# A change to a kernel

A Trainium2 kernel in raw Bass. Each change is traced through the code before it is run; then its result is given, and at the end why.

## The inputs

From the reference program:

~~~python
D_MODEL = 1024
BATCH = 1
SEQ = 512
DEPTH = 2
A_HEADS = 8
HEAD_DIM = 64
A_WIDTH = A_HEADS * HEAD_DIM
IDX_HEADS = 4
IDX_DIM = 64
TOPK_MAX = 256
Q_BLOCK = 128
ATTN_SCALE = HEAD_DIM ** -0.5
IDX_SCALE = (IDX_DIM ** -0.5) * (IDX_HEADS ** -0.5)
ROPE_THETA = 500000.0
ROT_DIM = HEAD_DIM // 4
B_HEADS = 4
B_DK = 32
B_DV = 64
B_KWIDTH = B_HEADS * B_DK
B_VWIDTH = B_HEADS * B_DV
GATE_RANK = 16
GATE_TAU = 16.0
CHUNK = 64
POOL_WINDOWS = (2, 4, 8, 16)
C_GROUPS = 4
C_GROUP_DIM = 64
C_WIDTH = C_GROUPS * C_GROUP_DIM
MIX_WIDTH = A_WIDTH + B_VWIDTH + C_WIDTH
SPLIT_SIZES = (
    A_WIDTH, A_WIDTH, A_WIDTH,
    IDX_HEADS * IDX_DIM, IDX_DIM, IDX_HEADS,
    B_KWIDTH, B_KWIDTH, B_VWIDTH, B_VWIDTH,
    GATE_RANK,
    C_WIDTH,
)
IN_WIDTH = sum(SPLIT_SIZES)
D_FF = 2816
CONV_WIDTH = 3
EPS = 1e-6
DEPTH_2 = 4
GRID_W = 64
CTX_LEN = 256
N_MIXERS = 3
MIX_WIDTH_2 = D_MODEL
A_HEADS_2 = 16
A_KV_HEADS = 4
A_GROUP = A_HEADS_2 // A_KV_HEADS
WIN_H = 8
WIN_W = 16
def setup_inputs(seed=0):
    out = dict(first_inputs(seed))
    for name, value in second_inputs(seed + 1).items():
        if name != "x":
            out[name + "_2"] = value
    return out
def setup_inputs(seed=0):
    import zlib
    import numpy as np
    out = dict(_drawn_inputs(seed))
    spreads = {}
    factors = {'b_gate': 8.0,
     'gla_norm_g': 5.83,
     'conv_b': 6.623,
     'final_norm_g': 2.865,
     'norm_g_2': 8.0,
     'ada_b_2': 7.922,
     'a_q_g_2': 8.0,
     'a_k_g_2': 8.0,
     'b_q_g_2': 8.0,
     'b_k_g_2': 8.0,
     'b_rpb_2': 8.0,
     'c_q_g_2': 8.0,
     'c_k_g_2': 8.0,
     'c_lam_q1_2': 64.0,
     'c_lam_k1_2': 64.0,
     'c_lam_q2_2': 7.657,
     'c_lam_k2_2': 8.0,
     'c_subln_g_2': 8.0}
    for name, (base, spread) in spreads.items():
        noise = np.random.default_rng([zlib.crc32(name.encode()), seed]).standard_normal(out[name].shape)
        drawn = base * np.exp(spread * noise) if base else spread * noise
        out[name] = __import__('jax').numpy.asarray(drawn.astype(out[name].dtype))
    for name, factor in factors.items():
        out[name] = (out[name] * factor).astype(out[name].dtype)
    return out
~~~

## The kernel

This version passes the check below. Parts that the changes do not touch are left out, as marked.

~~~python
from contextlib import ExitStack, contextmanager
import numpy as np
import concourse.bass as bass
from concourse import mybir
ALU = mybir.AluOpType
ACT = mybir.ActivationFunctionType
AX_X = mybir.AxisListType.X
F32 = mybir.dt.float32
F32R = mybir.dt.float32r
I32 = mybir.dt.int32
ds = bass.ds
P = 128
D = 1024
KD = D // P
S = 512
CTX = 256
N = S + CTX
# ... lines 18 to 36 left out
SWAPS = 4
# ... lines 38 to 43 left out
Q_WGU = Q_CB + FC
Q_POOL = Q_WGU + P
Q_ALL = Q_POOL + 2 * P
NEAR = 2 * P
# ... lines 48 to 54 stand in the diff
CONTEXT_GOES_ON = [i < LAYERS - 1 for i in range(LAYERS)]
LAMBDA_INIT = [0.8 - 0.6 * float(np.exp(-0.3 * i)) for i in range(LAYERS)]
NT = N // P
PAIRS2 = 8
K_TILES = [2, 8, 8]
GRID, ROWS = 64, S // 64
R_ADA, R_G, R_QG, R_KG, R_SUB, R_ALL = np.cumsum([0, 24, 8, 1, 1, 1]).tolist()
# ... lines 62 to 64 left out
    sems = [nc.alloc_semaphore(name=f"{name}_{at}") for name in names]
# ... lines 66 to 69 left out
def sbuf(nc, mem, name, shape, dtype=F32):
    return mem.enter_context(nc.sbuf_tensor(f"{name}_{nc.next_id()}", shape, dtype))
# ... lines 72 to 89 left out
LOADED = [f"loaded{i}" for i in range(RING)]
# ... lines 91 to 98 left out
def split_low(nc, pool, M, WS, pos, count, high, split, after=lambda j: None):
    after(0)
    for j in range(1, count):
        pool.wait_ge(high, j)
        nc.gpsimd.tensor_tensor(WS[j % 2][:, 1, :], M.W[:, (pos + j) % RING, :], WS[j % 2][:, 0, :],
                                ALU.subtract).then_inc(split, 1)
# ... lines 105 to 107 left out
def head_low(nc, M, slot):
    return nc.gpsimd.tensor_tensor(M.head[:, 1, :], M.W[:, slot % RING, :], M.head[:, 0, :], ALU.subtract)
def split_product(pe, out, a, b, start, stop):
    for n, (i, j) in enumerate(((0, 0), (0, 1), (1, 0))):
        last = pe.matmul(out, a(i), b(j), start=start and n == 0, stop=stop and n == 2)
    return last
def keep_running(pe, M, n, bank):
    for _ in range(n):
        pe.matmul(M.ps[:, bank, 256:512], M.const[:, C_ID:C_ID + P], M.const[:, 0:2 * P], start=True, stop=True)
def segments(n):
    return [(c, min(c + 512, n)) for c in range(0, n, 512)]
class SquareSum:
    SEMS = "squared", "squares_added", "summed", "rooted", "inverted"
    def __init__(self, nc, M, n, sq, added, sems):
        self.nc, self.M, self.n, self.sq, self.added = nc, M, n, sq, added
# ... lines 123 to 136 left out
    def sum_and_spread(self, pe):
        summed, rooted, inverted = self.ends
# ... lines 139 to 143 left out
        pe.wait_ge(inverted, 1)
        spread_root(pe, self.M, self.n)
    def root(self, act):
        summed, rooted, inverted = self.ends
        act.wait_ge(summed, 1)
        column_root(self.nc, self.M, self.n).then_inc(rooted, 1)
    def invert(self, dve):
        summed, rooted, inverted = self.ends
        dve.wait_ge(rooted, 1)
        self.nc.vector.reciprocal(self.M.rstd[:, 0:self.n // P], self.M.rstd[:, 0:self.n // P]).then_inc(inverted, 1)
def column_sums(pe, M, squares, bank, start, stop):
    for m in range(squares.shape[1] // P):
        last = pe.matmul(M.ps[:, bank + m, 0:1], squares[:, m * P:(m + 1) * P], M.const[:, C_ONE:C_ONE + 1],
# ... lines 157 to 161 left out
def spread_root(pe, M, n):
    for m in range(n // P):
        last = pe.matmul(root_columns(M, n)[:, m * P:(m + 1) * P], M.rstd[:, m:m + 1].broadcast_to([P, P]),
                         M.const[:, C_ID:C_ID + P], start=True, stop=True)
    return last
def root_columns(M, n):
    return M.ps[:, 7, 0:n] if n <= 512 else M.ps[:, 6:8, :].rearrange("p b n -> p (b n)")[:, 0:n]
def by_columns(ap):
    return ap.rearrange("p (r c) -> p c r", c=GRID)
def between_blocks(nc, M, ctx, pars, params2, const2, const2_dram):
# ... lines 172 to 186 stand in the diff
                sp.wait_ge(pars_loaded, 32)
                sp.wait_ge(moved, 16 * KD)
            @block.scalar
            def _(act):
                for k in range(KD):
# ... lines 192 to 195 left out
                    for c in range(2 * (k - 3), 2 * (k - 2)) if 3 <= k < 7 else ():
                        nc.scalar.activation(ctx_squares[:, c, :], M.xT[:, c, S:N], ACT.Square
                                             ).then_inc(ctx_squared, 1)
                act.wait_ge(added, 1)
                column_root(nc, M, N).then_inc(rooted, 1)
            @block.gpsimd
            def _(pool):
                def pair(x, k, done, summed):
                    pool.wait_ge(done, k + 2)
                    nc.gpsimd.tensor_tensor(x[:, k, :], x[:, k, :], x[:, k + 1, :], ALU.add).then_inc(summed, 1)
                for k in range(0, KD, 2):
                    pair(squares, k, squared, paired)
# ... lines 208 to 213 stand in the diff
                    pe.wait_ge(paired, i + 1)
                    last = column_sums(pe, M, squares[:, 2 * i, :], 0, i == 0, i == KD // 2 - 1)
                    for c in range(2 * (i - 2), 2 * (i - 1)) if i >= 2 else ():
                        pe.wait_ge(ctx_paired, c + 1)
                        last = column_sums(pe, M, ctx_squares[:, 2 * c, :], QT, c == 0, c == KD // 2 - 1)
                last.then_inc(added, 1)
                pe.wait_ge(inverted, 1)
                spread_root(pe, M, N)
            @block.vector
            def _(dve):
# ... lines 224 to 228 left out
                dve.wait_ge(pars_loaded, 32)
                nc.vector.tensor_scalar(pars[:, :, R_QG], pars[:, :, R_QG], HEAD ** -0.5, None, ALU.mult)
                modulate(nc, M, pars, 0, Chain(dve, vector_step))
                dve.wait_ge(rooted, 1)
                nc.vector.reciprocal(M.rstd[:], M.rstd[:]).then_inc(inverted, 1)
class NormedInput:
    SEMS = "scaled", "shifted", "input_high", "low_even", "low_odd"
    def __init__(self, nc, M, n, gains, shifts, h, sems):
        self.nc, self.M, self.n, self.gains, self.shifts, self.h = nc, M, n, gains, shifts, h
# ... lines 238 to 254 left out
    def make_low(self, engine, api, k):
        engine.wait_ge(self.high, k + 1)
        api.tensor_tensor(self.M.hs[:, 1, k, :self.n], self.h[:, k % 4, :self.n], self.M.hs[:, 0, k, :self.n],
                          ALU.subtract).then_inc(self.low[k % 2], 1)
# ... lines 259 to 267 left out
def start(nc, M, stream, x, const, const1, final_g, cond, positions, params):
# ... lines 269 to 273 left out
    with ExitStack() as mem:
# ... lines 275 to 277 left out
        with stage(nc, "head_split", "pos_loaded", "const_loaded", "cond_loaded", "ones_loaded", "rest_loaded", "vector_step",
                   "reduced", "squared", "eps_set", "paired", "summed", "rooted", "inverted",
                   *[f"x{i}_loaded" for i in range(4)]) as (block, sems):
            head_split, *sems = sems
            pos_loaded, const_loaded, cond_loaded, ones_loaded, rest_loaded, vector_step, reduced, squared = sems[:8]
            eps_set, paired, summed, rooted, inverted = sems[8:13]
            x_loaded = sems[13:]
            @block.sync
            def _(sp):
                for i in range(4):
                    sp.dma_start(M.xT[:, 2 * i:2 * i + 2, 0:S], x[:, 2 * i:2 * i + 2, :]).then_inc(x_loaded[i], 16)
                    if i == 0:
                        sp.dma_start(pos[:], positions.broadcast_to([P, S])).then_inc(pos_loaded, 16)
                        sp.dma_start(M.const1[:], const1).then_inc(const_loaded, 16)
                        sp.dma_start(M.const[:], const).then_inc(ones_loaded, 16)
# ... lines 293 to 299 left out
            def _(pe):
                pe.wait_ge(ones_loaded, 16)
# ... lines 302 to 304 left out
                for i, k in enumerate(range(KD // 2, KD, 2)):
# ... lines 306 to 308 left out
                pe.wait_ge(inverted, 1)
# ... lines 310 to 321 left out
            def _(dve):
                step = Chain(dve, vector_step)
# ... lines 324 to 328 left out
                step(nc.vector.tensor_scalar(turns[:], turns[:], magic, None, ALU.subtract))
# ... lines 330 to 337 left out
                dve.wait_ge(rooted, 1)
                nc.vector.reciprocal(M.rstd[:, 0:QT], M.rstd[:, 0:QT]).then_inc(inverted, 1)
            @block.scalar
            def _(act):
# ... lines 342 to 352 left out
                column_root(nc, M, S).then_inc(rooted, 1)
# ... lines 354 to 357 left out
def in_projection(nc, M, stream, first, pos, h):
# ... lines 359 to 362 left out
    with ExitStack() as mem:
# ... lines 364 to 372 left out
        with stage(nc, *LOADED, "high", "split", "multiplied", "evicted", "gates_copied", "act_copied", "cos_part",
                   "sin_part", "lead_cos", "turned", "logits_done", "relu_done", "relu_used", "wi_scaled", "scored",
                   "causal", "first_mask", "vector_step", *[f"swapped{i}" for i in range(SWAPS)],
                   "gate_done", "gate_biased", "log_step", "log_done", "decay_step", "eb_done", "kd_done", "kd_turned",
                   *NormedInput.SEMS
# ... lines 378 to 380 left out
            logits_done, relu_done, relu_used, wi_scaled, scored, causal, first_mask, vector_step = sems[10:18]
# ... lines 382 to 428 left out
            def _(pe):
# ... lines 430 to 436 left out
                def logits(m):
                    for u, (um, hd) in enumerate(units):
# ... lines 439 to 459 left out
                for n, t in enumerate(LATER_TILES):
# ... lines 461 to 476 left out
                for m in range(QT):
                    last = pe.transpose(M.ps[:, 3, m * P:(m + 1) * P], kd[:, m * P:(m + 1) * P],
                                        M.const[:, C_ID:C_ID + P])
# ... lines 480 to 537 left out
            def _(dve):
                def turn(n):
                    part, x = swap[:, n % SWAPS, :], M.prj[:, turned_tiles[n], :]
                    swap_landed(dve, n)
                    nc.vector.tensor_tensor(part, part, M.sin[:], ALU.mult).then_inc(sin_part, 1)
# ... lines 543 to 548 left out
                    nc.vector.tensor_tensor(x, x, part, ALU.add).then_inc(turned, 1)
# ... lines 550 to 556 left out
                for u, (m, hd) in enumerate(units):
                    dve.wait_ge(relu_done, u + 1)
                    n = (m + 1) * P
                    if hd == 0:
                        ins = nc.vector.tensor_scalar(score[:, m, 0:n], relu[:, u % 2, 0:n], wi[:, m, 0:1],
                                                      None, ALU.mult)
                    else:
                        ins = nc.vector.scalar_tensor_tensor(score[:, m, 0:n], relu[:, u % 2, 0:n],
                                                             wi[:, m, hd:hd + 1], score[:, m, 0:n],
                                                             ALU.mult, ALU.add)
                    ins.then_inc(relu_used, 1)
# ... lines 568 to 575 left out
                def steps(instruction_of):
                    nonlocal done
                    for m in tiles:
                        if done >= QT - 1:
                            dve.wait_ge(vector_step, done - QT + 2)
                        instruction_of(m).then_inc(vector_step, 1)
# ... lines 582 to 617 left out
                nc.vector.tensor_tensor(subs(soft[:]), last, subs(decay[:]), ALU.subtract).then_inc(decay_step, 1)
# ... lines 619 to 624 left out
def linear_stage(nc, M, stream, first, pos, n, consume, scratch=None, source=None, KC=KD,
                 out=None, next_par=None):
    slots = KD * KC // KD
    with nc.sbuf_tensor(f"WS_{nc.next_id()}", [P, 2, SLOT], F32R) as odd, stage(
            nc, *LOADED, "high", "split", "multiplied", "tile_taken", "source_high", "source_split",
            "stored", "par_loaded", *SquareSum.SEMS) as (block, sems):
# ... lines 631 to 694 left out
        def _(dve):
            if source is not None:
                for k in range(KC):
                    dve.wait_ge(source_high, k + 1)
                    nc.vector.tensor_tensor(M.hs[:, 1, k, 0:n], source[:, k, 0:n], M.hs[:, 0, k, 0:n],
                                            ALU.subtract).then_inc(source_split, 1)
# ... lines 701 to 709 left out
class Modulation:
    SEMS = (*LOADED, "row_done", "row_copied", "columns_done")
    def __init__(self, nc, M, row, index, stream, first, pos, sems, banks, columns):
        self.nc, self.M, self.index, self.stream, self.first, self.pos = nc, M, index, stream, first, pos
        self.loaded, (self.row_done, self.row_copied, self.columns_done) = sems[:RING], sems[RING:]
        self.banks, self.columns = banks, columns
        self.row = row
# ... lines 717 to 769 left out
class FarFactors:
    SEMS = "far_cleared", "far_diff", "far_exped", "far_done"
    def __init__(self, nc, M, mem):
        self.nc, self.M = nc, M
# ... lines 774 to 778 left out
    def differences(self, pool):
# ... lines 780 to 786 left out
        for a in range(1, BLOCKS):
            g.tensor_tensor(self.keys[:, a - 1, :, 0:a * R], ends[:, :, a - 1:a].broadcast_to([P, NSUB, a * R]),
                            decay[:, :, 0:a * R], ALU.subtract).then_inc(self.far_diff, 1)
# ... lines 790 to 806 left out
class MixedIn:
    SEMS = (*Modulation.SEMS, "pool_step", "pooled", "mixed", "mix_taken", *FarFactors.SEMS)
# ... lines 809 to 811 left out
        self.nc, self.M, self.far = nc, M, far
        self.modulation_at = index, stream, first, pos
        sb = lambda name, shape: sbuf(nc, mem, name, shape)
        self.row = sb("row", [P, 3 * D])
        self.u, self.v, self.w = sb("u", [P, 2, 16 + S]), sb("v", [P, 2, 16 + S]), sb("w", [P, 2, S])
    def use(self, sems):
        n = len(Modulation.SEMS)
        self.modulation = Modulation(self.nc, self.M, self.row, *self.modulation_at, sems[:n], (5,),
# ... lines 820 to 862 left out
    def __init__(self, nc, M, mem, n_queries, n_keys, q_tile, q_scale, k_tile, band=None):
        self.nc, self.n_keys, self.scale, self.band = nc, n_keys, q_scale, band
# ... lines 865 to 909 left out
class FirstRows:
    SEMS = "queries_high", "queries_low", "keys_high", "keys_low", "band_loaded", "windowed", "fronts_copied"
    def __init__(self, operands, q_cols, k_cols):
        self.o, self.band, self.q_cols, self.k_cols = operands, operands.band, q_cols, k_cols
# ... lines 914 to 941 left out
        for hd in range(2):
# ... lines 943 to 984 left out
def difference_attention(nc, M, W, operands, v_col, out, gate, minus):
# ... lines 986 to 991 left out
    with ExitStack() as mem:
# ... lines 993 to 1001 left out
        with stage(nc, "scored", "maxed", "exped", "inverted", "weight_known", "combined", "turned",
# ... lines 1003 to 1069 left out
            def _(act):
                for x in range(X + 6):
                    if 4 <= x < X + 4:
                        p, m = works[x - 4][1:3]
                        act.wait_ge(weighted, x - 3)
                        act.wait_ge(inverted, x - 3)
# ... lines 1076 to 1112 left out
            def _(dve):
                for x in range(X + 8):
                    if 1 <= x <= X:
                        y = x - 1
                        dve.wait_ge(exped, 2 * y + 2)
                        nc.vector.reciprocal(inv[:, 2 * y:2 * y + 2], total[:, 2 * y:2 * y + 2]).then_inc(inverted, 1)
                        dve.wait_ge(inverted, y + 1)
# ... lines 1120 to 1149 left out
        pairs = max(p for p, *_ in groups) + 1
        order = {(p, m): x for x, (_, p, m, *_) in enumerate(works)}
        per_pair = len(order) // pairs
        widths = per_pair * P
        with stage(nc, "vector_step", "mean_done", "rooted", "factor_done", "act_scaled", "dve_scaled", "out_turned",
                   "gated") as (block, sems):
            vector_step, mean_done, rooted, factor_done, act_scaled, dve_scaled, out_turned, gated = sems
# ... lines 1157 to 1159 left out
            def _(act):
                act.wait_ge(mean_done, 1)
                nc.scalar.activation(c1[:], c1[:], ACT.Sqrt).then_inc(rooted, 1)
                act.wait_ge(factor_done, 1)
                for p in range(pairs):
                    for t in range(half):
                        o = M.prj[:, p, t * P:(t + 1) * P]
                        ins = nc.scalar.activation(o, o, ACT.Copy, scale=column(p, t))
                    ins.then_inc(act_scaled, 1)
# ... lines 1169 to 1180 left out
            def _(dve):
# ... lines 1182 to 1190 left out
                dve.wait_ge(rooted, 1)
# ... lines 1192 to 1194 left out
                for q in range(pairs + 2):
                    if q < pairs:
                        for t in range(half, per_pair):
                            o = M.prj[:, q, t * P:(t + 1) * P]
                            ins = nc.vector.tensor_scalar(o, o, column(q, t), None, ALU.mult)
                        ins.then_inc(dve_scaled, 1)
# ... lines 1201 to 1205 left out
                    nc.vector.scalar_tensor_tensor(
                        out[:, p, 0:widths], M.ps[:, b:b + 2, :].rearrange("p b n -> p (b n)")[:, 0:widths], gate[1],
                        M.prj[:, gate[0] + p, 0:widths], ALU.mult, ALU.mult).then_inc(gated, 1)
# ... lines 1209 to 1212 left out
def attention_by_keys(nc, M, W, operands, v_col, out, gate=None, bias=None, side=None):
# ... lines 1214 to 1223 left out
    with ExitStack() as mem:
# ... lines 1225 to 1228 left out
        with stage(nc, "scored", "biased", "maxed", "exped", "inverted", "turned", "turn_copied",
                   "dve_turn_copied", "weighted", "gate_applied", "gated", "queries_high", "queries_low", "keys_high",
                   "keys_low", "band0_loaded", "band1_loaded", "windowed", "fronts_copied", *(side.SEMS if side else ())) as (block, sems):
# ... lines 1232 to 1270 left out
            def _(pe):
                for x in range(X + 2):
# ... lines 1273 to 1300 left out
                    if x >= 2:
# ... lines 1302 to 1314 left out
                        pe.wait_ge(inverted, y + 1)
# ... lines 1316 to 1362 left out
            def _(dve):
                def invert(y):
                    dve.wait_ge(exped, 2 * y + 2)
                    nc.vector.reciprocal(inv[:, 2 * y:2 * y + 2], total[:, 2 * y:2 * y + 2]).then_inc(inverted, 1)
                for x in range(X + 3):
                    if 1 <= x < X and not W.double(x):
                        invert(x - 1)
                    if x >= 3:
                        p, m = works[x - 3][1:3]
                        dve.wait_ge(weighted, x - 2)
                        for c, t, n in pieces(m):
                            dst, summed = out[:, p, t:t + n], M.ps[:, 7, c:c + n]
                            if gate is None:
                                ins = nc.vector.tensor_copy(dst, summed)
                            else:
                                ins = nc.vector.tensor_tensor(dst, summed, M.prj[:, gate[0] + p, t:t + n], ALU.mult)
                        ins.then_inc(gate_applied, 1)
                        dve.wait_ge(gate_applied, x - 2)
                        for c, t, n in pieces(m):
                            ins = nc.vector.tensor_tensor(out[:, p, t:t + n], out[:, p, t:t + n],
                                                          M.ps[:, 7, P + c:P + c + n], ALU.mult)
                        ins.then_inc(gated, 1)
# ... lines 1385 to 1420 left out
def gated_linear_attention(nc, M, far, index, stream, first, pos):
# ... lines 1422 to 1427 left out
    with ExitStack() as mem:
        sb = lambda name, shape: sbuf(nc, mem, name, shape)
        pair = sb("pair", [P, BLOCKS, R, NSUB, R])
        sums, after, fade = sb("sums", [P, S]), sb("after", [P, B_DV, NSUB]), sb("fade", [P, B_DV, NSUB])
        gained = sb("gained", [P, B_DV, NSUB])
        att = sb("att", [P, QT, B_H, P])
        row = sb("row", [P, 3 * D])
        sq, heads, rstd = sb("sq_o", [P, 2, S]), sb("heads", [P, 2, S]), sb("rstd_o", [P, 2, QT, 2])
        with stage(nc, "added", "gained_copied", "faded", "scanned", "cleared", "diff", "clamped", "exped", "times_k", "times_q",
                   "summed", "sums_copied", "att_summed", "att_copied", "out_done", "act_copied", "dve_copied", "squared",
                   "square_sum", "rooted", "inverted", "spread", "gated", "head_split",
                   *Modulation.SEMS) as (block_program, sems):
# ... lines 1440 to 1442 left out
            modulation = Modulation(nc, M, row, index, stream, first, pos, sems[24:], (6, 7), M.ps[:, 5, 0:6 * KD])
# ... lines 1444 to 1447 left out
            def _(pe):
# ... lines 1449 to 1527 left out
                pe.wait_ge(inverted, 1)
# ... lines 1529 to 1545 left out
            def _(act):
                rows = lambda g: modulation.copy_rows(act, range(g, g + 1))
# ... lines 1548 to 1580 left out
                nc.scalar.activation(rstd[:].rearrange("p i m x -> p (i m x)"), M.ps[:, 4, 0:4 * QT], ACT.Sqrt,
                                     bias=M.eps[:, 0:1], scale=1.0 / B_DV).then_inc(rooted, 1)
# ... lines 1583 to 1586 left out
            def _(dve):
# ... lines 1588 to 1593 left out
                for a in range(BLOCKS):
                    for i0, i1, n in wedges:
                        v.tensor_tensor(pair[:, a, i0:i1, :, 0:n], j_side(decay[:], a, i0, i1, n),
                                        i_side(decay[:], a, i0, i1, n), ALU.subtract).then_inc(diff, 1)
# ... lines 1598 to 1613 left out
                causal = const1[:, F_CAUS:F_CAUS + P].unsqueeze(1).broadcast_to([P, B_H, P])
# ... lines 1615 to 1625 left out
                dve.wait_ge(rooted, 1)
                v.reciprocal(rstd[:].rearrange("p i m x -> p (i m x)"), rstd[:].rearrange("p i m x -> p (i m x)")
                             ).then_inc(inverted, 1)
# ... lines 1629 to 1633 left out
def feed_forward(nc, M, stream, first, pos, gains, glu, consume, next_par):
    par = M.par
    with ExitStack() as mem:
# ... lines 1637 to 1641 left out
        with stage(nc, *LOADED, "high", "split", "multiplied", "a_copied", "tap", "silu_done", "b_taken",
                   "cleared", "glu_high", "glu_split", "tile_taken", "par_loaded", *NormedInput.SEMS,
                   *SquareSum.SEMS) as (block, sems):
# ... lines 1645 to 1648 left out
            squares = SquareSum(nc, M, S, cg[:, 0:2, :], cg[:, 2, :], sems[RING + 12 + len(NormedInput.SEMS):])
# ... lines 1650 to 1728 left out
            def _(dve):
# ... lines 1730 to 1735 left out
                for f in range(FC + 2):
                    if f >= 2:
                        dve.wait_ge(glu_high, f - 1)
                        nc.vector.tensor_tensor(glu[:, 1, f - 2, :], g[:, f % 2, :], glu[:, 0, f - 2, :],
                                                ALU.subtract).then_inc(glu_split, 1)
# ... lines 1741 to 1770 left out
def first_block(nc, M, stream, params):
    causal = lambda m: ((0, 0, (m + 1) * P),)
    with nc.Fori(0, DEPTH) as layer:
        base = layer * S_LAYER
        with ExitStack():
            half_stream = lambda name, chunks: nc.sbuf_tensor(f"{name}_{nc.next_id()}", [P, 2, chunks, S], F32R)
            with ExitStack() as mix:
# ... lines 1778 to 1790 left out
                with ExitStack() as sel:
# ... lines 1792 to 1795 left out
                    first_rows(nc, M, FirstRows(operands, (0, S), (0, S)))
# ... lines 1797 to 1810 left out
def modulate(nc, M, pars, i, step):
    par, mod = pars[:, i], M.mods[:, i]
    step(nc.vector.tensor_tensor(mod, mod, par[:, R_ADA:R_ADA + 3 * KD].unsqueeze(2).broadcast_to([P, 3 * KD, 2]),
# ... lines 1814 to 1818 left out
def values_projection(nc, M, stream, first, pos, gains, shifts, h):
# ... lines 1820 to 1823 left out
    with nc.sbuf_tensor(f"WS_{nc.next_id()}", [P, 2, SLOT], F32R) as odd, stage(
            nc, *LOADED, "high", "split", "multiplied", "copied",
            *NormedInput.SEMS) as (block, sems):
        WS = M.head, odd
        loaded, (high, split, multiplied, copied) = sems[:RING], sems[RING:RING + 4]
        normed = NormedInput(nc, M, N, gains, shifts, h, sems[RING + 4:])
# ... lines 1830 to 1868 left out
def tiles_projection(nc, M, stream, first, pos, widths, q_tiles, z_tile, rope, const2, modulate_next, rows_ahead=None,
                     map_weight=None):
    tiles = len(widths)
    gain = lambda t: M.par2[:, R_QG:R_QG + 1] if t < q_tiles else M.par2[:, R_KG:R_KG + 1]
    squares = M.prj[:, z_tile + 2:z_tile + 8, :]
# ... lines 1874 to 1880 stand in the diff
    pair_after = {z_tile + 2 + (i + 1) // 2: (2 * ((i + 1) // 2) - 1, 2 * ((i + 1) // 2)) for i in range(len(pairs) + 1)}
# ... lines 1882 to 1894 stand in the diff
        if map_weight:
            map_weight.use(sems[24:27])
        bank = lambda t: 2 * (t % 2)
        flat = lambda b, n: M.ps[:, b:b + 2, :].rearrange("p b n -> p (b n)")[:, 0:n]
        @block.sync
        def _(sp):
# ... lines 1901 to 1908 left out
            def wait_used(j):
                if rope and 0 <= j - 3 < z_tile:
# ... lines 1911 to 1916 left out
        def _(pool):
            def turn_cos(j):
                t = j - (2 if shared else 3)
                if rope and 0 <= t < z_tile:
# ... lines 1921 to 1926 stand in the diff
        @block.tensor
        def _(pe):
            def sum_rows(b):
                pe.wait_ge(squared, batches[b][-1] + 1)
                for i, (x, y) in enumerate(segments(N)):
                    for t in batches[b]:
                        if widths[t] > x:
                            u = t // 4
                            last = pe.matmul(M.ps[quarter(t), 4 + i, 0:y - x],
                                             const2[:, X_ROW + 30 - 2 * u:X_ROW + 62 - 2 * u],
                                             squares[:, t % 6, x:y], start=opens(t, x), stop=closes(t, x))
# ... lines 1938 to 1953 stand in the diff
                if t >= 2 + z_tile:
                    pe.wait_ge(gate_copied, t - 1 - z_tile)
                elif t >= 2:
                    pe.wait_ge(squared, t - 1)
                middle, end = pair_after.get(t, (-1, -1))
                for k in range(KD):
                    for i, (a, b) in enumerate(segments(widths[t])):
# ... lines 1961 to 1964 left out
                    if k == 3 and 0 <= middle < len(pairs):
                        spread_rows(middle)
                for b, batch in enumerate(batches):
                    if t == batch[-1] + 2:
                        sum_rows(b)
                if 0 <= end < len(pairs):
                    spread_rows(end)
        @block.scalar
        def _(act):
            for t in range(tiles):
                split_high(nc, act, M, WS, pos, t + 1, loaded, high, multiplied, KD)
                j, n = t - z_tile, widths[t]
# ... lines 1977 to 1981 left out
                if j == 2:
                    act.wait_ge(summed, len(batches))
                    for (a, b), used in zip(segments(N), (P, P if widths[0] == N else 2 * (z_tile - q_tiles) * 16)):
                        nc.scalar.activation(rows[0:used, a:b], M.ps[0:used, 4 + a // 512, 0:b - a], ACT.Sqrt,
                                             bias=M.eps[0:used, 0:1], scale=1.0 / HEAD).then_inc(rooted, 1)
                act.wait_ge(multiplied, KD * (t + 1))
                if t < z_tile:
# ... lines 1989 to 1994 left out
                if j < 2 and rope and shared:
                    act.wait_ge(turned, z_tile)
                if j == 7:
                    act.wait_ge(spread, len(pairs))
                nc.scalar.activation(M.prj[:, t, 0:n], flat(bank(t), n), ACT.Copy if j < 2 else ACT.Silu
                                     ).then_inc(gate_copied, 1)
                if j == 3:
                    act.wait_ge(gate_copied, 2)
                    z = M.prj[:, z_tile:z_tile + 2, 0:n]
                    nc.scalar.activation(z, z, ACT.Silu)
        @block.vector
        def _(dve):
            modulate_next(Chain(dve, modulated))
            if map_weight:
                map_weight.combine(dve)
            for t in range(z_tile if rope else 0):
                part, x = swap[:, t % 2, :], M.prj[:, t, 0:S]
                dve.wait_ge(swapped[t % 2], 64 * (t // 2 + 1))
                nc.vector.tensor_tensor(part, part, const2[:, X_SIN:X_SIN + S], ALU.mult).then_inc(sin_part, 1)
                dve.wait_ge(sin_part, t + 1)
                dve.wait_ge(cos_part, t + 1)
                nc.vector.tensor_tensor(x, x, part, ALU.add).then_inc(turned, 1)
# ... lines 2017 to 2024 stand in the diff
                dve.wait_ge(spread, i + 1)
                for n, t in enumerate(pair):
                    x = M.prj[:, t, 0:widths[t]]
                    nc.vector.tensor_tensor(x, x, flat(4 + 2 * n, widths[t]), ALU.mult).then_inc(normed, 1)
class MapWeight:
    SEMS = "lam_loaded", "lam_step", "exp_done"
    def __init__(self, nc, M, mem, lams, lambda_init, par):
        self.nc, self.M, self.lams, self.lambda_init, self.par = nc, M, lams, lambda_init, par
# ... lines 2033 to 2036 left out
    def load(self, sp):
        sp.dma_start(self.lam[:].rearrange("p i j n -> p (i j n)"), self.lams.broadcast_to([P, 4 * HEAD])
# ... lines 2039 to 2042 left out
    def combine(self, dve):
        v, M = self.nc.vector, self.M
# ... lines 2045 to 2049 left out
        step(v.tensor_tensor(M.minus[:], self.dots[:, 1:2], self.dots[:, 0:1], ALU.subtract))
        step(v.tensor_scalar(M.minus[:], M.minus[:], self.lambda_init, None, ALU.subtract))
        v.tensor_scalar(M.sub_gain[:], self.par[:, R_SUB:R_SUB + 1], 1.0 - self.lambda_init, None, ALU.mult)
def first_rows(nc, M, rows):
    band = rows.band
    with stage(nc, *FirstRows.SEMS) as (block, sems):
        rows.use(sems)
        if band:
            @block.sync
            def _(sp):
                rows.load(sp)
        @block.tensor
        def _(pe):
            keep_running(pe, M, 14 if band else 5, 0)
        @block.gpsimd
        def _(pool):
            rows.key_low(pool)
            if band:
                rows.copy_fronts(pool)
                rows.add_windows(pool)
        @block.scalar
        def _(act):
            rows.highs(act)
        @block.vector
        def _(dve):
            rows.query_low(dve)
def second_block(nc, M, stream, first, ctx, params2, const2_dram, bias_dram, lams, out):
    at = first
    latent = lambda m: (2 * m, ((0, 0, S), (S, S, CTX)), None)
    context = lambda m: (2 * m, ((S, 0, CTX),), None)
# ... lines 2080 to 2085 stand in the diff
        between_blocks(nc, M, ctx, pars, params2, const2, const2_dram)
        for i, kind in enumerate(KINDS):
            M.par2 = pars[:, i]
            go_on = CONTEXT_GOES_ON[i]
            n_out = N if go_on else S
            M.mod = M.mods[:, i]
            k_tiles = K_TILES[kind]
            z_tile = PAIRS2 + k_tiles
            with ExitStack() as mix:
                M.prj = sbuf(nc, mix, "prj", [P, z_tile + KD, N])
                M.v_width = P * k_tiles
                M.vtok = sbuf(nc, mix, "vtok", [P, NT, M.v_width])
                hs = lambda: nc.sbuf_tensor(f"hs_{nc.next_id()}", [P, 2, KD, N], F32R)
                if kind == 0:
# ... lines 2100 to 2106 stand in the diff
                if ahead:
                    operands = new_operands()
                    rows = FirstRows(operands, (0, S), (0, N))
                with ExitStack() as project:
                    last = KINDS.index(2)
                    weight = MapWeight(nc, M, project, lams, LAMBDA_INIT[last], pars[:, last]) if i == 0 else None
                    M.hs = sbuf(nc, project, "hs", [P, 2, KD, N], F32R)
# ... lines 2114 to 2116 left out
                    tiles_projection(nc, M, stream, at, at % RING, [n_out] * PAIRS2 + [N] * k_tiles + [n_out] * KD,
                                     PAIRS2, z_tile, kind != 1, const2,
                                     lambda step: i + 1 < LAYERS and modulate(nc, M, pars, i + 1, step),
                                     rows if ahead else None, weight)
                    at += z_tile + KD
                tiles = [latent(m) for m in range(QT)]
                if kind == 1:
                    context_keys = (S, NEAR, CTX)
                    tiles = ([(2 * m + 1, ((m * P, 0, NEAR), context_keys), (0, 0, NEAR)) for m in range(QT - 1)] +
                             [("edges", ((0, 0, P), (S - P, P, P), context_keys), (0, 0, NEAR))])
                groups = [(p, (0, S), (0, N), tiles) for p in range(PAIRS2)]
                if go_on:
                    groups += [(p, (S, N), (S, N), [context(m) for m in range(QT, NT)]) for p in range(PAIRS2)]
                works = Works(groups, (lambda p: p // 4) if kind == 0 else None)
# ... lines 2131 to 2133 left out
                if not ahead:
                    first_rows(nc, M, FirstRows(operands, (0, S), (0, N)))
                z = M.prj[:, z_tile:z_tile + KD, :]
                if kind == 2:
                    difference_attention(nc, M, works, operands, v_col, z, (z_tile, M.sub_gain[:, 0:1]), M.minus)
                else:
                    bias_at = lambda s, m, hd: operands.band_at[:, s, hd, NEAR * (m == "edges"):NEAR * (m == "edges") + NEAR]
                    attention_by_keys(nc, M, works, operands, v_col, z, gate=(z_tile, 1.0), bias=bias_at)
                operands_mem.close()
                def consume(v, t, psum):
                    for s, (a, b) in enumerate(segments(n_out)):
# ... lines 2145 to 2151 left out
def program(nc, x, positions, stream, params, const, const1, final_g, cond, ctx, params2, const2, bias_band,
            lams, out):
    with ExitStack() as mem:
        sb = lambda *spec: sbuf(nc, mem, *spec)
        M = Memory()
        M.xT = sb("xT", [P, KD, N])
        M.W = sb("W", [P, RING, SLOT])
        M.head = sb("head", [P, 2, SLOT], F32R)
        M.const = sb("const", [P, C_ALL])
        M.eps, M.fg, M.rstd = sb("eps", [P, 1]), sb("fg", [P, KD]), sb("rstd", [P, NT])
        M.mods = sb("mods", [P, LAYERS, 3 * KD, 2])
        M.ps = mem.enter_context(nc.psum_tensor("ps", [P, 8, 512], F32))
        with ExitStack() as one:
# ... lines 2165 to 2168 left out
            start(nc, M, stream, x, const, const1, final_g, cond, positions, params)
            first_block(nc, M, stream, params)
        second_block(nc, M, stream, DEPTH * S_LAYER, ctx, params2, const2, bias_band, lams, out)
def near_columns(edges):
    q, k = np.arange(P) // ROWS, np.arange(NEAR) // ROWS
    return ((q + GRID - 8) % GRID, k + 32 * (k >= 16)) if edges else (q + 8, k)
def constants():
    c, f, x = (np.zeros((P, n), np.float32) for n in (C_ALL, F_ALL, X_ALL))
    i = np.arange(P)
    c[i, C_ID + i] = 1
# ... lines 2179 to 2193 left out
    ang = pos * freq[i % 16][:, None]
    x[:, X_COS:X_COS + S] = np.cos(ang)
    x[:, X_SIN:X_SIN + S] = np.where((i % 64 < 32)[:, None], -np.sin(ang), np.sin(ang))
    for e in range(2):
        q_col, k_col = near_columns(e)
# ... lines 2199 to 2204 stand in the diff
    return w.reshape(k // P, P, n // P, P).transpose(2, 0, 1, 3).reshape(-1, KD, P, P).transpose(
        0, 2, 1, 3).reshape(-1, P, SLOT)
def wide_slots(w, cols):
    k, n = w.shape
# ... lines 2209 to 2215 left out
def first_stream(w_in, ada_w, w_out, w_up, w_down):
    parts = []
    off = np.cumsum([0, 512, 512, 512, 256, 64, 4, 128, 128, 256, 256, 16, 256])
# ... lines 2219 to 2245 left out
def second_stream(w_ins, w_outs):
    parts = []
    for i, kind in enumerate(KINDS):
        w_in, w_out = w_ins[kind][i // 3], w_outs[kind][i // 3]
        kv = K_TILES[kind] * P
        q, k, v, z = np.split(w_in, [D, D + kv, D + 2 * kv], 1)
        if kind == 0:
# ... lines 2253 to 2257 left out
def second_params(ada_b, norm_g, q_gs, k_gs, sub_g):
    par = np.zeros((LAYERS, P, R_ALL), np.float32)
    for i, kind in enumerate(KINDS):
        par[i, :, R_ADA:R_ADA + 24] = columns(ada_b[i])
        par[i, :, R_G:R_G + KD] = columns(norm_g[i])
        par[i, :, R_QG] = np.concatenate([halves_first(q_gs[kind][i // 3], 0)] * 2)
        par[i, :, R_KG] = np.concatenate([halves_first(k_gs[kind][i // 3], 0)] * 2)
        if kind == 2:
            par[i, :, R_SUB] = sub_g[i // 3]
    return par
def bias_bands(rpb):
    wide = np.zeros((16, 2 * ROWS - 1, 2 * GRID - 1), rpb.dtype)
    wide[:, :, 48:79] = rpb
    row = np.arange(NEAR)[None, :] % ROWS - np.arange(P)[:, None] % ROWS + ROWS - 1
    kinds = []
    for e in range(2):
        q_col, k_col = near_columns(e)
        kinds.append(wide[:, row, k_col[None, :] - q_col[:, None] + GRID - 1])
    v = np.stack(kinds, 2)
    return v.reshape(PAIRS2, 2, P, 2 * NEAR).transpose(0, 2, 1, 3).reshape(PAIRS2, P, -1)
# ... lines 2278 to 2292 left out
def kernel(**inputs):
    import concourse.bacc as bacc
    from concourse.bass_utils import run_bass_kernel_spmd
    a = {k: np.asarray(v) for k, v in inputs.items()}
    const, const1, const2 = constants()
    rows = lambda v: np.ascontiguousarray(v.T.reshape(KD, P, -1).transpose(1, 0, 2))
    arrays = {
        "x": rows(a["x"][0]),
# ... lines 2301 to 2307 left out
        "const": const,
        "const1": const1,
        "final_g": np.ascontiguousarray(columns(a["final_norm_g"])),
        "cond": rows(padded(np.stack([a["c_2"][0], a["c_ctx_2"]], 1), P // 4).T),
        "ctx": rows(a["ctx_2"][0]),
        "params2": second_params(a["ada_b_2"], a["norm_g_2"], [a[f"{k}_q_g_2"] for k in "abc"],
                                 [a[f"{k}_k_g_2"] for k in "abc"], a["c_subln_g_2"]),
        "const2": const2,
# ... lines 2316 to 2322 stand in the diff
    program(nc, *args, out)
    r = run_bass_kernel_spmd(nc, [{f"in_{n}_dram": v for n, v in arrays.items()}], core_ids=[0]
                             ).results[0]["out_dram"]
    r = r.transpose(1, 0, 2).reshape(D, GRID, ROWS).transpose(2, 1, 0)
    return np.ascontiguousarray(r.reshape(S, D))[None]
~~~

## The check

Each version is built for the chip and then run in the instruction-level simulator with its race detector on. The run must end, and the outputs must be finite and agree with the reference within bounds. A version can fail by a data race, a semaphore race, a deadlock, NaN or inf, wrong values, a read of memory that it has not written, or a refusal by the build. The simulator fills memory that was never written with NaN and refuses most reads of bytes that still belong to an earlier tile.

## Change 1, to the kernel above

~~~diff
--- before.py
+++ after.py
@@ -48,7 +48,7 @@
 C_ID, C_ONE, C_ALL = 0, P, 2 * P
 F_SUM, F_CAUS, F_INV, F_RST, F_CNT, F_B64, F_PICK, F_ALL = np.cumsum(
     [0, P + SUB, P, 1, S, 2 * S, P, 2]).tolist()
-X_COS, X_SIN, X_ROW, X_WIN, X_ALL = np.cumsum([0, S, S, 64, 2 * NEAR]).tolist()
+X_COS, X_SIN, X_ROW, X_WIN, X_SPREAD, X_ALL = np.cumsum([0, S, S, 64, 2 * NEAR, 4 * P]).tolist()
 LAYERS = 4
 assert LAYERS == 2 * DEPTH
 KINDS = [i % 3 for i in range(LAYERS)]
@@ -172,15 +172,18 @@
     with ExitStack() as mem:
         turned = sbuf(nc, mem, "turned", [P, KD, S])
         squares, ctx_squares = sbuf(nc, mem, "squares", [P, KD, S]), sbuf(nc, mem, "ctx_squares", [P, KD, CTX])
+        ones_at = sbuf(nc, mem, "ones_at", [P, 4, P])
         with stage(nc, "scaled", "moved", "squared", "paired", "added", "ctx_loaded", "ctx_squared", "ctx_paired",
-                   "pars_loaded", "rooted", "inverted", "vector_step") as (block, sems):
+                   "pars_loaded", "rooted", "inverted", "vector_step", "ones_loaded") as (block, sems):
             (scaled, moved, squared, paired, added, ctx_loaded, ctx_squared, ctx_paired, pars_loaded, rooted, inverted,
-             vector_step) = sems
+             vector_step, ones_loaded) = sems
             @block.sync
             def _(sp):
                 sp.dma_start(M.xT[:, :, S:N], ctx).then_inc(ctx_loaded, 16)
                 sp.dma_start(pars[:], params2.rearrange("l p n -> p l n")).then_inc(pars_loaded, 16)
                 sp.dma_start(const2[:], const2_dram[:, 0:X_WIN]).then_inc(pars_loaded, 16)
+                sp.dma_start(ones_at[:].rearrange("p v n -> p (v n)"), const2_dram[:, X_SPREAD:X_ALL]
+                             ).then_inc(ones_loaded, 16)
                 for k in range(KD):
                     sp.wait_ge(scaled, k + 1)
                     sp.dma_start(M.xT[:, k, 0:S], turned[:, k, :]).then_inc(moved, 16)
@@ -208,6 +211,8 @@
                     if k >= 4:
                         pair(ctx_squares, 2 * k - 8, ctx_squared, ctx_paired)
                         pair(ctx_squares, 2 * k - 6, ctx_squared, ctx_paired)
+                pool.wait_ge(ones_loaded, 16)
+                nc.gpsimd.tensor_copy(M.spreads[:], ones_at[:])
             @block.tensor
             def _(pe):
                 for i in range(KD // 2):
@@ -1874,7 +1879,6 @@
     rows = M.prj[:, z_tile + 7, :]
     batches = [range(t, min(t + 4, z_tile)) for t in range(0, z_tile, 4)]
     pairs = [(t, t + 1) for t in range(0, z_tile, 2)]
-    row = lambda t: P // 4 * (t % 4) + 2 * (t // 4)
     quarter = lambda t: slice(P // 4 * (t % 4), P // 4 * (t % 4) + P // 4)
     opens = lambda t, a: t < 4 or widths[t - 4] <= a
     closes = lambda t, a: t + 4 >= z_tile
@@ -1882,13 +1886,15 @@
     with ExitStack() as mem, stage(
             nc, *LOADED, "high", "split", "multiplied", "evicted", "squared", "summed", "rooted", "inverted", "spread",
             "normed", "gate_copied", "even_swapped", "odd_swapped", "cos_part", "sin_part", "turned",
-            "modulated", *FirstRows.SEMS, *MapWeight.SEMS) as (block, sems):
+            "modulated", *FirstRows.SEMS, *MapWeight.SEMS, "rows_high", "rows_split") as (block, sems):
         WS = M.head, sbuf(nc, mem, "WS", [P, 2, SLOT], F32R)
+        row_parts = sbuf(nc, mem, "row_parts", [P, 2, N], F32R)
         shared = z_tile == 2 * PAIRS2
         swap = M.prj[:, z_tile:z_tile + 2, 0:S] if shared else sbuf(nc, mem, "swap", [P, 2, S])
         loaded, sems = sems[:RING], sems[RING:]
         high, split, multiplied, evicted, squared, summed, rooted, inverted, spread, normed, gate_copied = sems[:11]
         swapped, (cos_part, sin_part, turned, modulated) = sems[11:13], sems[13:17]
+        rows_high, rows_split = sems[27:29]
         rows_at = z_tile + 6
         if rows_ahead:
             rows_ahead.use(sems[17:24])
@@ -1921,6 +1927,12 @@
                     pool.wait_ge(swapped[t % 2], 64 * (t // 2 + 1))
                     nc.gpsimd.tensor_tensor(M.prj[:, t, 0:S], M.prj[:, t, 0:S], const2[:, X_COS:X_COS + S],
                                             ALU.mult).then_inc(cos_part, 1)
+                if j == z_tile + 3:
+                    pool.wait_ge(inverted, 1)
+                    nc.gpsimd.tensor_copy(row_parts[:, 0, 0:S], rows[:, 0:S]).then_inc(rows_high, 1)
+                    pool.wait_ge(rows_high, 1)
+                    nc.gpsimd.tensor_tensor(row_parts[:, 1, 0:S], rows[:, 0:S], row_parts[:, 0, 0:S], ALU.subtract
+                                            ).then_inc(rows_split, 1)
                 if rows_ahead and j == rows_at:
                     rows_ahead.lows(pool)
             split_low(nc, pool, M, WS, pos, tiles + 1, high, split, turn_cos)
@@ -1938,16 +1950,15 @@
                 last.then_inc(summed, 1)
             def spread_rows(i):
                 if i == 0:
-                    pe.wait_ge(inverted, 1)
+                    pe.wait_ge(rows_split, 2)
                 else:
                     pe.wait_ge(normed, 2 * i)
                 for s, (x, y) in enumerate(segments(N)):
-                    for n, t in enumerate(pairs[i]):
-                        for hd in range(2) if widths[t] > x else ():
-                            r = row(t) + hd
-                            last = pe.matmul(M.ps[64 * hd:64 * hd + 64, 4 + 2 * n + s, 0:y - x],
-                                             M.const[quarter(t), C_ID + r:C_ID + r + 1].broadcast_to([P // 4, 64]),
-                                             rows[quarter(t), x:y], start=True, stop=True)
+                    for part in range(2):
+                        for n, t in enumerate(pairs[i]):
+                            if widths[t] > x:
+                                last = pe.matmul(M.ps[:, 4 + 2 * n + s, 0:y - x], M.spreads[quarter(t), t // 4, :],
+                                                 row_parts[quarter(t), part, x:y], start=part == 0, stop=part == 1)
                 last.then_inc(spread, 1)
             for t in range(tiles):
                 split_ready(pe, split, t)
@@ -2017,8 +2028,12 @@
             dve.wait_ge(rooted, 2)
             for a, b in segments(N):
                 used = P if a == 0 or widths[0] == N else 2 * (z_tile - q_tiles) * 16
-                ins = nc.vector.reciprocal(rows[0:used, a:b], rows[0:used, a:b])
-            ins.then_inc(inverted, 1)
+                nc.vector.reciprocal(rows[0:used, a:b], rows[0:used, a:b]).then_inc(inverted, 1)
+            dve.wait_ge(inverted, 2)
+            nc.vector.tensor_copy(row_parts[0:used, 0, S:N], rows[0:used, S:N]).then_inc(rows_high, 1)
+            dve.wait_ge(rows_high, 2)
+            nc.vector.tensor_tensor(row_parts[0:used, 1, S:N], rows[0:used, S:N], row_parts[0:used, 0, S:N], ALU.subtract
+                                    ).then_inc(rows_split, 1)
             if rope:
                 dve.wait_ge(turned, z_tile)
             for i, pair in enumerate(pairs):
@@ -2080,6 +2095,7 @@
     with ExitStack() as two:
         sb = lambda name, shape: sbuf(nc, two, name, shape)
         const2 = M.const2 = sb("const2", [P, X_WIN])
+        M.spreads = sbuf(nc, two, "spreads", [P, 4, P], F32R)
         pars = sb("par2", [P, LAYERS, R_ALL])
         M.gain, M.shift = sb("gain", [P, 2, KD]), sb("shift", [P, 2, KD])
         M.minus, M.sub_gain = sb("minus", [P, 1]), sb("sub_gain", [P, 1])
@@ -2100,7 +2116,7 @@
                     k_tile, v_col = (lambda t: PAIRS2 + t // 4), (lambda t: t // 4 * P)
                 else:
                     k_tile, v_col = (lambda t: PAIRS2 + t), (lambda t: t * P)
-                band = (bias_dram, const2_dram[:, X_WIN:X_ALL]) if kind == 1 else None
+                band = (bias_dram, const2_dram[:, X_WIN:X_SPREAD]) if kind == 1 else None
                 operands_mem = mix.enter_context(ExitStack())
                 ahead = kind == 0
                 new_operands = lambda: RowOperands(nc, M, operands_mem, n_out, N, 0, 1.0, k_tile, band)
@@ -2199,6 +2215,8 @@
         start = np.clip(q_col - 8, 0, GRID - 16)[:, None]
         x[:, X_WIN + e * NEAR:X_WIN + (e + 1) * NEAR] = np.where((k_col >= start) & (k_col < start + 16), 0, -BIG)
     x[i, X_ROW + 30 + i // 64] = 1
+    for v in range(4):
+        x[:, X_SPREAD + v * P:X_SPREAD + (v + 1) * P] = i[:, None] % 32 == 2 * v + i // 64
     return c, f, x
 def tile_slots(w):
     k, n = w.shape
@@ -2316,7 +2334,7 @@
         "bias_band": np.ascontiguousarray(bias_bands(a["b_rpb_2"][0])),
         "lams": np.concatenate([a[f"c_lam_{k}_2"][0] for k in ("q1", "k1", "q2", "k2")])[None],
     }
-    nc = bacc.Bacc("TRN2", target_bir_lowering=False, num_devices=1)
+    nc = bacc.Bacc("TRN2", target_bir_lowering=False, num_devices=1, dynamic_dma_scratch_size=1024)
     args = [nc.dram_tensor(f"in_{n}_dram", v.shape, mybir.dt.from_np(v.dtype), kind="ExternalInput").ap()
             for n, v in arrays.items()]
     out = nc.dram_tensor("out_dram", (P, KD, S), F32, kind="ExternalOutput").ap()
~~~

### Trace

1. Hunks in order.
 - Constants: `X_SPREAD` is inserted and `X_ALL` grows by 4*P columns.
 - `between_blocks`: adds `ones_at` [P,4,P], semaphore `ones_loaded`, one DMA, and one GpSimd copy into `M.spreads`.
 - `tiles_projection` setup: drops `row`, adds semaphores `rows_high` and `rows_split` and buffer `row_parts` [P,2,N] in F32R.
 - GpSimd in `turn_cos`: at `j == z_tile + 3` it writes both halves of `row_parts` over columns 0:S.
 - TensorE `spread_rows`: waits `rows_split` 2 and multiplies `M.spreads` by `row_parts` into banks 4 to 7.
 - VectorE: `inverted` is now raised once per segment, and VectorE writes `row_parts` over S:N.
 - `second_block`: allocates `M.spreads` and narrows the band slice.
 - `constants()` fills the new columns, and the DMA scratch size is set to 1024.

2. Constant layout. `X_WIN` spans 2*NEAR = 512 columns and ends at `X_SPREAD`, so `X_WIN:X_SPREAD` is the same band as the old `X_WIN:X_ALL`. `X_SPREAD:X_ALL` is 512 columns, equal to `ones_at` flattened as 4*128. Both sides are 512 fp32 per partition. The shapes agree.

3. Is `M.spreads` written before its first read? The DMA raises `ones_loaded` by 16. `pool.wait_ge(ones_loaded, 16)` has only that increment to meet it. The copy of all four 128-column blocks follows, SBUF to SBUF, which GpSimd may do. The copy carries no semaphore, and the readers are in a later `stage`. The body of `stage` is left out, so its end-of-block ordering is not decided by printed lines, but the last `spread_root` of `between_blocks` likewise leaves its result to a later stage without an increment. No fault is shown here.

4. Does the spread matrix pick the right row? `sum_rows` for tile t uses u = t // 4 and a 32-column window from `X_ROW + 30 - 2u`. The 1 at `X_ROW + 30 + i // 64` then lands at window column 2u + i // 64. The new constant is 1 where k % 32 == 2v + i // 64, with v = t // 4. For t = 5: quarter 32:64, v = 1, rows 34 and 35 feed output halves 0:64 and 64:128. For t = 15: quarter 96:128, v = 3, rows 102 and 103. These agree with the old `row(t) + hd`. Index t // 4 reaches 3 at z_tile = 16, inside `M.spreads`.

5. PSUM in `spread_rows`. For s = 0 the banks are 4 and 6, for s = 1 they are 5 and 7. In order: part 0 of n = 0 in bank 4 (start), part 0 of n = 1 in bank 6 (start), then part 1 into 4 and into 6 (stop). Does one group's start clear the other? The Trainium skill's PSUM page limits the clear to the bank of the output and the quadrants written, and the two open groups are in different banks. Tiles t and t+1 use different row quarters, but again in different banks; within a bank both parts use the same quarter. The output is 512 or 256 columns, at most one bank. Both operands are F32R. This closes.

6. Unwritten parts of `row_parts`. With n_out = N, `used` = P. In the last layer kind is 0, z_tile = 10, and `used` = 2*2*16 = 64 for S:N. Only t = 8 and 9 have width above 512, and their quarters are 0:32 and 32:64. All within 64. Columns 0:S are written over all 128 partitions. No unwritten read follows.

7. `inverted` now has two increments. Both come from VectorE, segment 0:512 first and 512:768 second. GpSimd waits for 1 and reads only `rows[:, 0:S]`. Can the second increment stand in for the first? The Trainium skill gives VectorE a strict FIFO queue and one engine raises both, so 1 means the first segment. VectorE itself waits for 2 before copying S:N. Sound.

8. Can the new waits lock? The last batch sums on TensorE at t = z_tile + 1, ScalarE takes roots in its turn t = z_tile + 2 after splitting tile z_tile + 3, and GpSimd's hook is at j = z_tile + 3. TensorE calls `spread_rows(0)` after the matmuls of t = z_tile + 2, since `pair_after[z_tile + 2]` = (-1, 0). None of the producers needs that spread. GpSimd's earlier work needs tile z_tile + 3's high part, which precedes the roots on ScalarE. No cycle is visible.

9. `rows_high`. Two increments exist: GpSimd's `tensor_copy(row_parts[:, 0, 0:S], ...).then_inc(rows_high, 1)` and VectorE's `tensor_copy(row_parts[0:used, 0, S:N], ...).then_inc(rows_high, 1)`. GpSimd waits for 1, VectorE for 2. VectorE's 2 needs both, so its own copy has landed. Which increment meets GpSimd's 1? Is VectorE's copy ordered after GpSimd's? VectorE reaches its copy after `dve.wait_ge(inverted, 2)`, both increments its own; nothing there waits on GpSimd's copy. GpSimd's copy waits only on `inverted` 1. So the copies are unordered.

10. By hand: VectorE sets `inverted` to 1, inverts 256 more columns, sets 2, copies 256 columns, and raises `rows_high` to 1. GpSimd, released at 1 or later if still busy with `split_low`, copies 512 columns. If VectorE ends first, `rows_high` is 1 while GpSimd's copy is still running, and `pool.wait_ge(rows_high, 1)` passes. The subtract then reads `row_parts[:, 0, 0:S]` with no completion behind it. Another schedule meets the wait with GpSimd's own increment. The wait does not name one increment.

11. `rows_split` has the same two producers, but its only wait is TensorE's for 2, the full total, so both must have landed. That use is sound.

12. Space. `row_parts` adds 6144 bytes and `M.spreads` 2048 per partition in projection stages, while the scratch argument changes as well. The total cannot be formed from the printed lines.

13. Weighing. Addressing, banks, coverage and progress hold. The fault is step 9: GpSimd's wait for `rows_high` 1 can be met by an unordered VectorE increment, in each layer's projection. The unordered pair exists whatever the timing. The unguarded read-after-write on GpSimd is its consequence and ranks behind. The forecast is a semaphore race on `rows_high`.

Verdict before the run: it fails with a semaphore race (chance of passing: 5 in 100).

### Result

The version failed with a semaphore race.

~~~text
SemaphoreRace: DVE (I-9508) increments semaphore 131:rows_high_8184 from 1 to 2 and is not ordered after Pool (I-8340)'s wait for it >= 1, which can be met by Pool (I-8338) (incremented it to 1) and also by this update: on hardware the wait may pass after either.
~~~

## Trying a fix

Step 9 found this: the message's Pool I-8338 is the counted `rows_high` increment, I-8340 carries the wait for 1, and DVE I-9508 is the unordered second increment. Ordering VectorE's copy after GpSimd's increment suffices; `inverted` has one producer and `rows_split` is awaited at its full total, so neither needs mending.

~~~diff
--- before.py
+++ after.py
@@ -2031,4 +2031,5 @@
                 nc.vector.reciprocal(rows[0:used, a:b], rows[0:used, a:b]).then_inc(inverted, 1)
             dve.wait_ge(inverted, 2)
+            dve.wait_ge(rows_high, 1)
             nc.vector.tensor_copy(row_parts[0:used, 0, S:N], rows[0:used, S:N]).then_inc(rows_high, 1)
             dve.wait_ge(rows_high, 2)
~~~

VectorE can now add its count only after GpSimd's copy has landed, so `rows_high` 1 always means GpSimd's half and 2 means both. The new wait cannot close a cycle: GpSimd's copy needs only `inverted` 1 and earlier work, and VectorE's turning precedes this point. No semaphore or memory is added. The remaining risk is a later fault or a value error that the stopped run had not reached. Chance of passing: 87 in 100.

The patched version passed the check.

The run confirms that the message is gone and that the added wait locks nothing in the simulator; the patched version was not run on a chip. It removes the race but adds more order than needed. The two copies write disjoint columns, 0:S and S:N, and could overlap, which the patch gives up. The forecast's "cannot close a cycle" leaned partly on a left-out line of `split_low`. No other printed place needs mending.

## Why change 1 failed

For a wait for at least a count, an increment that the wait did not count is safe when it is ordered after the wait, or after the increments that the wait counted. The message gives the first half; the second is how the simulator's race detector judges, and the patched run bears it out. Before the change TensorE read `rows` directly, behind `inverted`, which VectorE alone raised, once.

On a chip GpSimd's wait could pass before its own copy completes. The subtract reads the same partitions, so the same Q7 cores wrote them; the Trainium skill's GPSIMD page warns of reading what a different core wrote. Harm is therefore unclear.

The trace in hindsight. Step 9 decided it, and step 11 holds: `rows_split` is awaited only at its total of 2. Recounted: `used` = 2*(10-8)*16 = 64, the parts buffer 2*768*4 = 6144 bytes, the spreads 4*128*4 = 2048 bytes, and `pair_after` at z_tile + 2 is (-1, 0). Step 10 did not ask whether Q7 core order alone protects the subtract, so harm on a chip stays open. The patched version keeps the layout, banks, spread matrix and space of steps 2 to 6 and 12, adds one wait to the order of step 8, and passes, so the simulator raised none of those doubts. Steps 3, 8 and 12 leaned on left-out lines: the body of `stage`, parts of `split_low`, and the space total.

To carry over. When more than one producer raises a semaphore, check for each wait below its full total that every increment the wait does not count is ordered after the wait or after the increments that it counts.
